# A change to a kernel

A Trainium2 kernel in Tile for eight cores. Each change is traced through the code before it is run; then its result is given, and at the end why.

## The reference

~~~python
import math
import jax, jax.numpy as jnp
from jax import lax
import numpy as np
D_MODEL = 1024
BATCH = 1
SEQ = 1024
DEPTH = 1
D_MIX = D_MODEL
D_SSM = D_MIX // 2
SSM_GROUP = 16
N_SSM_GROUPS = D_SSM // SSM_GROUP
SSM_STATE = 64
N_DIR = 2
D_FOURIER = D_MIX - D_SSM
N_FOURIER_HEADS = 4
FOURIER_HEAD_DIM = D_FOURIER // N_FOURIER_HEADS
D_FF = 2816
CONV_WIDTH = 3
RMS_EPS = 1e-6
DT_MIN = 1e-3
DT_MAX = 1e-1
kernel_name = "hymba_style_s5_fnet_convffn_encoder"
def rmsnorm(x, g):
    xf = x.astype(jnp.float32)
    y = xf * lax.rsqrt(jnp.mean(xf * xf, axis=-1, keepdims=True) + RMS_EPS)
    return (y * g.astype(jnp.float32)).astype(x.dtype)
def _ssm_combine(left, right):
    a_l, b_l = left
    a_r, b_r = right
    return a_r * a_l, a_r * b_l + b_r
def s5_direction(uf, lam_re, lam_im, log_dt, b_re, b_im, c_re, c_im, reverse):
    f32 = jnp.float32
    lam = lax.complex(lam_re.astype(f32), lam_im.astype(f32))
    dt = jnp.exp(log_dt.astype(f32))[:, None]
    lam_bar = jnp.exp(lam * dt)
    b = lax.complex(b_re.astype(f32), b_im.astype(f32))
    b_bar = ((lam_bar - 1.0) / lam)[..., None] * b
    c = lax.complex(c_re.astype(f32), c_im.astype(f32))
    bu = jnp.einsum('gph,blgh->blgp', b_bar, uf)
    a = jnp.broadcast_to(lam_bar, (1, uf.shape[1]) + lam_bar.shape)
    _, states = lax.associative_scan(_ssm_combine, (a, bu), reverse=reverse, axis=1)
    return jnp.einsum('ghp,blgp->blgh', c, states).real
def s5_mixer(u, lam_re, lam_im, log_dt, b_re, b_im, c_re, c_im, d_skip, w_glu, b_glu):
    bsz, L, _ = u.shape
    uf = u.astype(jnp.float32)
    ug = uf.reshape(bsz, L, N_SSM_GROUPS, SSM_GROUP)
    y = (s5_direction(ug, lam_re[0], lam_im[0], log_dt[0], b_re[0], b_im[0], c_re[0], c_im[0], False)
         + s5_direction(ug, lam_re[1], lam_im[1], log_dt[1], b_re[1], b_im[1], c_re[1], c_im[1], True))
    y = (y.reshape(bsz, L, D_SSM) + d_skip.astype(jnp.float32) * uf).astype(u.dtype)
    z = jax.nn.gelu(y)
    return z * jax.nn.sigmoid(z @ w_glu + b_glu)
def fourier_mixer(v, w_fourier):
    bsz, L, _ = v.shape
    vh = v.astype(jnp.float32).reshape(bsz, L, N_FOURIER_HEADS, FOURIER_HEAD_DIM)
    mixed = jnp.fft.fft2(vh, axes=(1, 3), norm='ortho').real.astype(v.dtype)
    out = jnp.einsum('blhc,hcd->blhd', mixed, w_fourier)
    return out.reshape(bsz, L, D_FOURIER)
def conv_ffn(h, w_up, conv_w, conv_b, w_down):
    L = h.shape[1]
    up = h @ w_up
    half = CONV_WIDTH // 2
    padded = jnp.pad(up, ((0, 0), (half, half), (0, 0)))
    conv = conv_b
    for k in range(CONV_WIDTH):
        conv = conv + conv_w[k] * padded[:, k:k + L]
    gate, val = jnp.split(conv, 2, axis=-1)
    return (jax.nn.gelu(gate) * val) @ w_down
def setup_float32(seed: int = 0) -> dict:
    key = jax.random.key(0)
    ks = jax.random.split(key, 24)
    f32 = jnp.float32
    G, P, H = N_SSM_GROUPS, SSM_STATE, SSM_GROUP
    def nrm(k, shape, scale):
        return jax.random.normal(k, shape, f32) * scale
    x = jax.random.normal(ks[0], (BATCH, SEQ, D_MODEL), f32)
    g_mix = 1.0 + nrm(ks[1], (DEPTH, D_MODEL), 0.02)
    w_in = nrm(ks[2], (DEPTH, D_MODEL, D_MIX), D_MODEL ** -0.5)
    ssm_lam_re = -0.5 * jnp.exp(nrm(ks[3], (DEPTH, N_DIR, G, P), 0.05))
    n_idx = jnp.arange(P, dtype=f32)
    ssm_lam_im = math.pi * n_idx + nrm(ks[4], (DEPTH, N_DIR, G, P), 0.01)
    ssm_log_dt = jax.random.uniform(ks[5], (DEPTH, N_DIR, G), f32,
                                    math.log(DT_MIN), math.log(DT_MAX))
    b_scale = (2.0 * H) ** -0.5
    ssm_b_re = nrm(ks[6], (DEPTH, N_DIR, G, P, H), b_scale)
    ssm_b_im = nrm(ks[7], (DEPTH, N_DIR, G, P, H), b_scale)
    c_scale = P ** -0.5
    ssm_c_re = nrm(ks[8], (DEPTH, N_DIR, G, H, P), c_scale)
    ssm_c_im = nrm(ks[9], (DEPTH, N_DIR, G, H, P), c_scale)
    ssm_d = nrm(ks[10], (DEPTH, D_SSM), 1.0)
    w_glu = nrm(ks[11], (DEPTH, D_SSM, D_SSM), D_SSM ** -0.5)
    b_glu = nrm(ks[12], (DEPTH, D_SSM), 0.02)
    w_fourier = nrm(ks[13], (DEPTH, N_FOURIER_HEADS, FOURIER_HEAD_DIM, FOURIER_HEAD_DIM),
                    FOURIER_HEAD_DIM ** -0.5)
    w_out = nrm(ks[14], (DEPTH, D_MIX, D_MODEL), D_MIX ** -0.5)
    g_ffn = 1.0 + nrm(ks[15], (DEPTH, D_MODEL), 0.02)
    w_up = nrm(ks[16], (DEPTH, D_MODEL, 2 * D_FF), D_MODEL ** -0.5)
    conv_w = nrm(ks[17], (DEPTH, CONV_WIDTH, 2 * D_FF), CONV_WIDTH ** -0.5)
    conv_b = nrm(ks[18], (DEPTH, 2 * D_FF), 0.02)
    w_down = nrm(ks[19], (DEPTH, D_FF, D_MODEL), D_FF ** -0.5)
    g_final = 1.0 + nrm(ks[20], (D_MODEL,), 0.02)
    return {
        "x": x, "g_mix": g_mix, "w_in": w_in,
        "ssm_lam_re": ssm_lam_re, "ssm_lam_im": ssm_lam_im, "ssm_log_dt": ssm_log_dt,
        "ssm_b_re": ssm_b_re, "ssm_b_im": ssm_b_im, "ssm_c_re": ssm_c_re, "ssm_c_im": ssm_c_im,
        "ssm_d": ssm_d, "w_glu": w_glu, "b_glu": b_glu, "w_fourier": w_fourier,
        "w_out": w_out, "g_ffn": g_ffn, "w_up": w_up, "conv_w": conv_w, "conv_b": conv_b,
        "w_down": w_down, "g_final": g_final,
    }
def reference_float32(x, g_mix, w_in, ssm_lam_re, ssm_lam_im, ssm_log_dt, ssm_b_re, ssm_b_im,
              ssm_c_re, ssm_c_im, ssm_d, w_glu, b_glu, w_fourier, w_out, g_ffn, w_up,
              conv_w, conv_b, w_down, g_final):
    h = x
    for i in range(DEPTH):
        xn = rmsnorm(h, g_mix[i])
        proj = xn @ w_in[i]
        u = proj[..., :D_SSM]
        v = proj[..., D_SSM:]
        y_ssm = s5_mixer(u, ssm_lam_re[i], ssm_lam_im[i], ssm_log_dt[i], ssm_b_re[i],
                         ssm_b_im[i], ssm_c_re[i], ssm_c_im[i], ssm_d[i], w_glu[i], b_glu[i])
        y_fft = fourier_mixer(v, w_fourier[i])
        h = h + jnp.concatenate([y_ssm, y_fft], axis=-1) @ w_out[i]
        h = h + conv_ffn(rmsnorm(h, g_ffn[i]), w_up[i], conv_w[i], conv_b[i], w_down[i])
    return rmsnorm(h, g_final)
_drawn_inputs = setup_float32
def setup_float32(seed=0):
    import zlib
    import numpy as np
    out = dict(_drawn_inputs(seed))
    spreads = {}
    factors = {'g_mix': 4.707,
     'ssm_lam_re': 8.0,
     'b_glu': 8.0,
     'g_ffn': 4.033,
     'conv_b': 4.046,
     'g_final': 2.95}
    for name, (base, spread) in spreads.items():
        noise = np.random.default_rng([zlib.crc32(name.encode()), seed]).standard_normal(out[name].shape)
        drawn = base * np.exp(spread * noise) if base else spread * noise
        out[name] = __import__('jax').numpy.asarray(drawn.astype(out[name].dtype))
    for name, factor in factors.items():
        out[name] = (out[name] * factor).astype(out[name].dtype)
    return out
def setup_inputs():
    return {k: jnp.asarray(v).astype(jnp.bfloat16) for k, v in setup_float32(0).items()}
def reference(**inputs):
    out = reference_float32(**{k: v.astype(jnp.float32) for k, v in inputs.items()})
    return jax.tree.map(lambda v: v.astype(jnp.bfloat16), out)
~~~

## The kernel

This version passes the check below. Parts that the changes do not touch are left out, as marked.

~~~python
import math
import ml_dtypes
import numpy as np
import concourse.bass as bass
from concourse import mybir
from concourse.libnrt import get_dma_mask_from_physical
from concourse.replica_groups import PhysicalAddress, logical_to_physical_core_id
AF = mybir.ActivationFunctionType
ALU = mybir.AluOpType
BF = mybir.dt.bfloat16
F32 = mybir.dt.float32
ALL = ("core_a", "core_b", "hbm")
GROUPS = [list(range(8))]
TWO_PI = 2.0 * math.pi
NFF = 11
NPRE = 5
NOWN = 4
NDN = 4
EPS = 1e-6
MAGIC = 12582912.0
TURN = 2.0 * math.pi * (1 - 1e-6)
C_ID, C_CC, C_SC, C_IOTA, C_ALT = 0, 128, 256, 384, 512
C_END = 514
def input_shard_spec():
    return {
        "ssm_lam_re": (None, None, ALL, None),
        "ssm_lam_im": (None, None, ALL, None),
        "ssm_log_dt": (None, None, ALL),
        "ssm_b_re": (None, None, ALL, None, None),
        "ssm_b_im": (None, None, ALL, None, None),
        "ssm_c_re": (None, None, ALL, None, None),
        "ssm_c_im": (None, None, ALL, None, None),
        "ssm_d": (None, ALL),
        "w_fourier": (None, ("core_a", "core_b"), None, "hbm"),
    }
# ... lines 36 to 54 left out
def _route(arm, rank):
    base = arm.logical - arm.logical % 8
    dst = logical_to_physical_core_id(base + rank)
    return PhysicalAddress.from_phys(dst), get_dma_mask_from_physical(arm.pa.phys, dst)
def kernel(tc, ins, outs):
    nc = tc.nc
    V, S, G, T = nc.vector, nc.scalar, nc.gpsimd, nc.tensor
    out = outs[0]
    c_np, cs_np, ed_np = _constants()
    cst_d = nc.inline_tensor(c_np, "cst")
# ... lines 65 to 68 left out
    with tc.sbuf_pool(name="wp", bufs=1) as wp, tc.psum_pool(name="ps", bufs=8) as pp:
        def ps(shape, dt=F32):
            return pp.tile(shape, dt, tag="b", name="b")
        sp = wp
        def sb(shape, dt, name, pool=None):
            return (pool or sp).tile(shape, dt, name=name, tag=name)
        wup = [sb([128, 2, 1408], BF, f"wup{k}", wp) for k in range(8)]
        wout = sb([128, 8, 1024], BF, "wout", wp)
        wglu = sb([128, 4, 512], BF, "wglu", wp)
        cst = sb([128, C_END], BF, "cst_sb", wp)
# ... lines 79 to 84 left out
        zz = sb([64, 8, 130], BF, "zz", wp)
# ... lines 86 to 91 left out
        ones = sb([128, 128], BF, "ones", wp)
# ... lines 93 to 98 left out
        dum = sb([128, 2], F32, "dum", wp)
        ident = cst[:, C_ID : C_ID + 128]
        with tc.sbuf_pool(name="fp", bufs=1) as fp:
# ... lines 102 to 104 left out
            ET = mybir.EngineType
            man = tc.manual_schedule(engines={ET.PE, ET.DVE, ET.Activation, ET.Pool, ET.SP})
            man.__enter__()
            pst = sb([128, 128], BF, "pst")
            ld4 = sb([128, 2], BF, "ld4")
            V.memset(pst[:], 0.0)
            V.memset(dum[:], 0.0)
            S.dma_start(out=ld4[64:68, :], in_=ins["ssm_log_dt"][0].rearrange("d g -> g d"))
            S.dma_start(
# ... lines 114 to 124 left out
            wf = sb([128, 64], BF, "wf")
# ... lines 126 to 135 left out
            cstg = sb([64, 2, 2, 64], BF, "cstg")
# ... lines 137 to 141 left out
            for j in range(8):
                nc.sync.dma_start(out=xr[:, j, :], in_=xv[:, j, :])
                if j == 1:
                    nc.sync.dma_start(out=win[:, :, 64:192], in_=w_in[:, :, bass.ds((pid // 2) * 128 + 512, 128)])
                if j == 2:
                    nc.sync.dma_start(out=win[:, :, 0:64], in_=w_in[:, :, bass.ds(pid * 64, 64)])
            dc1 = sb([16, 4], BF, "dc1")
            sh = sb([16, 240], BF, "sh")
            V.memset(sh[:], 0.0)
            G.dma_start(out=dc1[:], in_=ins["ssm_d"][0].rearrange("(g h) -> h g", h=16))
            dk16 = sb([16, 4, 16], BF, "dk16")
            G.tensor_copy(sh[:, 112:128], cst[0:16, C_ID : C_ID + 16])
            G.tensor_scalar_mul(hid[:], ident, 0.5)
            G.tensor_mul(
                dk16[:], cst[0:16, C_ID : C_ID + 16].unsqueeze(1).to_broadcast([16, 4, 16]),
                dc1[:].unsqueeze(2).to_broadcast([16, 4, 16]),
            )
            cs = sb([128, 8, 1024], BF, "cs")
            vB = sb([128, 128], BF, "vB")
            half = pid % 2
# ... lines 162 to 180 left out
            def load_small(n):
                for _ in range(n):
                    o, i = small.pop(0)
                    nc.sync.dma_start(out=o, in_=i)
# ... lines 185 to 192 left out
                load_small(3)
            nc.sync.dma_start(out=xown[:], in_=x_d[0, bass.ds(pid * 128, 128), :])
            nc.sync.dma_start(out=gfin[:], in_=ins["g_final"].rearrange("(o d) -> o d", o=1).to_broadcast([128, 1024]))
            wu = ins["w_up"][0].rearrange("(k p) (b s c) -> s k p b c", p=128, b=2, s=2)
            wd = ins["w_down"][0].rearrange("(s t p) c -> s t p c", s=2, p=128)
            def load_up(k):
                for b in range(2):
                    nc.sync.dma_start(
                        out=wup[k][:, b, :], in_=wu[bass.ds(half, 1), k, :, b, :].rearrange("s p c -> (s p) c")
                    )
            for k in range(NPRE):
                load_up(k)
            V.memset(ones[:], 1.0)
            V.memset(zz[:, 0, 0:1], 0.0)
            V.memset(zz[:, 7, 129:130], 0.0)
            V.memset(yf[:, 0, 0:1], 0.0)
            V.memset(yf[:, 7, 129:130], 0.0)
            V.memset(mhalf[:], -0.5)
            X = sb([128, 2, 4, 128], BF, "X")
            V.memset(X[0:64, :, :, 0:1], 0.0)
            V.memset(X[64:128, :, :, 127:128], 0.0)
            bb16 = sb([128, 2, 4, 16], BF, "bb16")
            CW = sb([128, 2, 4, 17, 16], BF, "CW")
            V.memset(CW[0:64, :, :, 0:8, :], 0.0)
            V.memset(CW[64:128, :, :, 9:17, :], 0.0)
            NQ = 9
# ... lines 219 to 225 left out
            def x_transpose(j):
                tps[j] = ps([128, 8, 128], BF)
                for k in range(8):
                    T.transpose(tps[j][:, k, :], xr[:, j, 128 * k : 128 * k + 128], ident)
            def x_square(j):
                S.activation(junk, xr[:, j, :], AF.Square, accum_out=ss[:, j : j + 1])
            def x_evict(j):
                V.tensor_copy(xT[:, j], tps[j][:])
            def rstd(h):
                s_ = slice(4 * h, 4 * h + 4)
                G.tensor_scalar(rinv[:, s_], ss[:, s_], 1.0 / 1024, EPS, ALU.mult, ALU.add)
                G.tensor_tensor(rinv[:, s_], rinv[:, s_], mhalf[:, 0:4], ALU.pow)
            def project(jp):
                pjs[jp] = ps([128, 2, 192])
                for jj in range(2):
                    for k in range(8):
                        T.matmul(
                            pjs[jp][:, jj, :], xT[:, 2 * jp + jj, k, :], Wc[:, k, :], start=k == 0, stop=k == 7
                        )
            def evict_u(jp):
                V.tensor_mul(
                    utok[:, :, 2 * jp : 2 * jp + 2, :].rearrange("c g j h -> c j g h"),
                    pjs[jp][:, :, 0:64].rearrange("c j (g h) -> c j g h", h=16),
                    rinv[:, 2 * jp : 2 * jp + 2].unsqueeze(2).unsqueeze(3).to_broadcast([128, 2, 4, 16]),
                )
            def evict_v(jp):
                for jj in range(2):
                    j = 2 * jp + jj
                    S.activation(pq[:, j, :], pjs[jp][:, jj, 64:192], AF.Identity, scale=rinv[:, j : j + 1])
            V.tensor_copy(
                pst[64:68, :].rearrange("g (d p) -> g d p", d=2),
                ld4[64:68, :].unsqueeze(2).to_broadcast([4, 2, 64]),
            )
            pps = ps([128, 128], BF)
            T.transpose(pps[:], pst[:], ident)
            prm = sb([128, 3, 4], F32, "prm")
            V.tensor_copy(prm[:], pps[:, 0:96].rearrange("p (k c) -> p k c", k=3)[:, :, 0:4])
            dt = sb([128, 4], F32, "dt")
            S.activation(dt[:], prm[:, 2, :], AF.Exp)
            lam = prm[:, 0:2, :]
            lsq = sb([128, 2, 4], F32, "lsq")
            V.tensor_mul(lsq[:], lam, lam)
            ab = sb([128, 2, 4], F32, "ab")
# ... lines 269 to 274 left out
            V.tensor_mul(aq[:], qio, ab[:, 0, :].unsqueeze(1).to_broadcast([128, NQ, 4]))
            eq = sb([128, NQ, 4], F32, "eq")
            S.activation(eq[:], aq[:], AF.Exp)
            th = sb([128, 2, NQ, 4], F32, "th")
            rd = sb([128, 2, NQ, 4], F32, "rd")
            V.tensor_mul(th[:, 1], qio, ab[:, 1, :].unsqueeze(1).to_broadcast([128, NQ, 4]))
            V.reciprocal(den[:], den[:])
# ... lines 282 to 286 left out
            sc = sb([128, 2, NQ, 4], F32, "sc")
            S.activation(sc[:], th[:], AF.Sin, scale=TURN)
            rot = sb([128, 2, 4, 128], F32, "rot")
            kk = sb([128, 2, 4, 128], F32, "kk")
            cio = cst[:, C_IOTA : C_IOTA + 128].unsqueeze(1).to_broadcast([128, 4, 128])
            V.tensor_mul(rot[:, 1], cio, th[:, 1, 8, :].unsqueeze(2).to_broadcast([128, 4, 128]))
            rdec = sb([128, 4, 128], F32, "rdec")
            G.tensor_copy(rdec[:], eq[:, 8, :].unsqueeze(2).to_broadcast([128, 4, 128]))
            G.memset(rdec[:, :, 0:1], 0.0)
            for j in range(2):
                x_transpose(j)
                x_square(j)
                x_evict(j)
            ab_ps = ps([128, 128])
            T.matmul(ab_ps[:, 0:64], cst[:, C_CC : C_CC + 128], wf[:], start=True, stop=True)
            T.matmul(ab_ps[:, 64:128], cst[:, C_SC : C_SC + 128], wf[:], start=True, stop=True)
            AB = sb([128, 128], BF, "AB")
            V.tensor_copy(AB[:], ab_ps[:])
            wt_ps = ps([128, 8, 128], BF)
            for k in range(8):
                T.transpose(wt_ps[:, k, :], win[:, k, 64:192], ident)
            WvT = sb([128, 8, 128], BF, "WvT")
            V.tensor_copy(WvT[:], wt_ps[:])
            gm = gmx[:].unsqueeze(2)
            wv_ps = [ps([128, 4, 128]) for _ in range(2)]
            for k in range(8):
                T.matmul(wv_ps[k // 4][:, k % 4, :], WvT[:, k, :], AB[:], start=True, stop=True)
            G.tensor_mul(Wc[:, :, 0:64], win[:, :, 0:64], gm.to_broadcast([128, 8, 64]))
            for h in range(2):
                V.tensor_mul(
                    Wc[:, 4 * h : 4 * h + 4, 64:192], wv_ps[h][:],
                    gm[:, 4 * h : 4 * h + 4].to_broadcast([128, 4, 128]),
                )
            G.tensor_scalar_add(rot[:, 0], rot[:, 1], 0.25)
            G.tensor_scalar(kk[:, 0], rot[:, 0], MAGIC, MAGIC, ALU.add, ALU.subtract)
            G.tensor_sub(rot[:, 0], rot[:, 0], kk[:, 0])
            pw = sb([128, 2, NQ, 4], F32, "pw")
            V.tensor_mul(pw[:], sc[:], eq[:].unsqueeze(1).to_broadcast([128, 2, NQ, 4]))
            nn = sb([128, 2, 4], F32, "nn")
            V.tensor_scalar_add(nn[:, 0], pw[:, 0, 1], -1.0)
            V.tensor_copy(nn[:, 1], pw[:, 1, 1])
            pwb = sb([128, 2, 8, 4], F32, "pwb")
            V.tensor_copy(pwb[0:64], pw[0:64, :, 7::-1, :])
            V.tensor_copy(pwb[64:128], pw[64:128, :, 0:8, :])
            x_transpose(2)
            x_square(2)
            x_evict(2)
            project(0)
            q1 = sb([128, 2, 4], F32, "q1")
            q2 = sb([128, 2, 4], F32, "q2")
            V.tensor_mul(q1[:], nn[:], li[:, 0].unsqueeze(1).to_broadcast([128, 2, 4]))
            V.tensor_mul(q2[:], nn[:], li[:, 1].unsqueeze(1).to_broadcast([128, 2, 4]))
            qq = sb([128, 2, 4], F32, "qq")
            V.tensor_add(qq[:, 0], q1[:, 0], q2[:, 1])
            V.tensor_sub(qq[:, 1], q1[:, 1], q2[:, 0])
            x_transpose(3)
            x_square(3)
            x_evict(3)
            b1 = sb([128, 2, 4, 16], F32, "b1")
            b2 = sb([128, 2, 4, 16], F32, "b2")
            BSH = [128, 2, 4, 16]
            V.tensor_mul(b1[:], bst[:], qq[:, 0].unsqueeze(2).unsqueeze(1).to_broadcast(BSH))
            V.tensor_mul(b2[:], bst[:], qq[:, 1].unsqueeze(2).unsqueeze(1).to_broadcast(BSH))
            bb = sb([128, 2, 4, 16], F32, "bb")
            V.tensor_sub(bb[:, 0], b1[:, 0], b2[:, 1])
            V.tensor_add(bb[:, 1], b1[:, 1], b2[:, 0])
            V.tensor_copy(bb16[:, 0], bb[:, 0])
            V.tensor_scalar_mul(bb16[:, 1], bb[:, 1], -1.0)
            rstd(0)
            x_transpose(4)
            x_square(4)
            x_evict(4)
            project(1)
            BL = sb([128, 2, 4, 128], BF, "BL")
            m1 = sb([128, 2, 4, 128], BF, "m1")
            m2 = sb([128, 2, 4, 128], BF, "m2")
            SH = [128, 4, 8, 16]
            def bc_b(ri):
                return bb[:, ri].unsqueeze(2).to_broadcast(SH)
            def bc_p(ri):
                return pwb[:, ri].rearrange("p j g -> p g j").unsqueeze(3).to_broadcast(SH)
            def v4(m):
                return m[:, :, 0:128].rearrange("p g (j h) -> p g j h", h=16)
            G.tensor_mul(v4(m2[:, 0]), bc_b(1), bc_p(1))
            G.tensor_mul(v4(m2[:, 1]), bc_b(1), bc_p(0))
            V.tensor_mul(v4(m1[:, 0]), bc_b(0), bc_p(0))
            x_transpose(5)
            x_square(5)
            evict_v(0)
            x_evict(5)
            V.tensor_mul(v4(m1[:, 1]), bc_b(0), bc_p(1))
            evict_u(0)
            V.tensor_scalar(kk[:, 1], rot[:, 1], MAGIC, MAGIC, ALU.add, ALU.subtract)
            x_transpose(6)
            x_square(6)
            x_evict(6)
            V.tensor_sub(rot[:, 1], rot[:, 1], kk[:, 1])
            project(2)
            x_transpose(7)
            x_square(7)
            rstd(1)
            x_evict(7)
            evict_u(1)
            V.tensor_sub(BL[:, 0], m1[:, 0, :, 0:128], m2[:, 0, :, 0:128])
            V.tensor_add(BL[:, 1], m1[:, 1, :, 0:128], m2[:, 1, :, 0:128])
            rt = sb([128, 2, 4, 128], BF, "rt")
            S.activation(rt[:], rot[:], AF.Sin, scale=TURN)
            evict_v(1)
            project(3)
            bt_ps = ps([128, 2, 4, 128], BF)
            for ri in range(2):
                for g in range(4):
                    T.transpose(bt_ps[:, ri, g, :], BL[:, ri, g, :], ident)
            BT = sb([128, 2, 4, 128], BF, "BT")
            S.copy(BT[:], bt_ps[:])
            c_ps = ps([128, 2, 64], BF)
            for ri in range(2):
                T.transpose(
                    c_ps[:, ri, :], cstg[:, ri].rearrange("q d p -> q (d p)"), cst[0:64, C_ID : C_ID + 64]
                )
            cc = sb([128, 2, 4, 16], F32, "cc")
            V.tensor_copy(cc[:].rearrange("p r g h -> p r (g h)"), c_ps[:])
            evict_u(2)
            evict_u(3)
            evict_v(2)
            evict_v(3)
            S.activation(dum[:, 0:1], rt[:, 0, 0, 0:1], AF.Gelu_apprx_tanh)
            u_ps = ps([128, 4, 128], BF)
            for g in range(4):
                T.transpose(u_ps[:, g, :], utok[:, g].rearrange("c j h -> c (j h)"), ident)
            U = sb([128, 4, 128], BF, "U")
            CO = sb([128, 2, 4, 8, 16], BF, "CO")
            SQ = [128, 4, NQ, 16]
            m1c = sb([128, 2, 4, 144], BF, "m1c")
            m2c = sb([128, 2, 4, 144], BF, "m2c")
            def bc_c(ri):
                return cc[:, ri].unsqueeze(2).to_broadcast(SQ)
            def bc_q(ri):
                return pw[:, ri].rearrange("p q g -> p g q").unsqueeze(3).to_broadcast(SQ)
            def v9(m):
                return m.rearrange("p g (j h) -> p g j h", h=16)
            G.tensor_mul(v9(m2c[:, 0]), bc_c(1), bc_q(1))
            G.tensor_mul(v9(m2c[:, 1]), bc_c(1), bc_q(0))
            V.tensor_mul(v9(m1c[:, 0]), bc_c(0), bc_q(0))
            V.tensor_copy(U[:], u_ps[:])
            V.tensor_mul(v9(m1c[:, 1]), bc_c(0), bc_q(1))
            e_ps = [ps([128, 4, 128]) for _ in range(2)]
            E = sb([128, 2, 4, 128], BF, "E")
            for ri in range(2):
                for g in range(4):
                    T.matmul(e_ps[ri][0:64, g, :], BT[:, ri, g, 0:64], U[:, g, :], start=True, stop=True)
                    T.matmul(e_ps[ri][64:128, g, :], BT[:, ri, g, 64:128], U[:, g, ::-1], start=True, stop=True)
                S.copy(E[:, ri], e_ps[ri][:])
            for ri in range(2):
                o = ALU.subtract if ri == 0 else ALU.add
                V.tensor_tensor(CW[0:64, ri, :, 8:17, :], v9(m1c[:, ri])[0:64], v9(m2c[:, ri])[0:64], o)
                V.tensor_tensor(CW[64:128, ri, :, 8::-1, :], v9(m1c[:, ri])[64:128], v9(m2c[:, ri])[64:128], o)
            cosT, sinT = rt[:, 0], rt[:, 1]
            t1 = [sb([128, 4, 128], BF, f"t1{i}") for i in range(4)]
            G.tensor_mul(t1[3][:], E[:, 1], cosT)
            ep = ps([64, 512])
            op_ = ps([64, 512])
            e5 = ps([64, 8])
# ... lines 450 to 456 left out
            TT = sb([16, 4, 240], BF, "TT")
# ... lines 458 to 467 left out
            os_ = hg[0:64].rearrange("p a b -> p (a b)")[:, 0:513]
            S.copy(es[:, 0:512], ep[:])
            S.copy(es[:, 512:513], e5[:, 0:1])
            S.copy(TT[:, 0:2], tt_ps[0][:])
            S.copy(TT[:, 2:4], tt_ps[1][:])
            k_ps = ps([128, 4, 128])
            for j in range(8):
                a = 16 * (7 - j)
                T.matmul(k_ps[:], sh[:, a : a + 128], TT[:, :, a : a + 128], start=j == 0, stop=j == 7)
            S.copy(CO[0:64], CW[0:64, :, :, 9:17, :])
            S.copy(CO[64:128], CW[64:128, :, :, 0:8, :])
            S.copy(os_[:, 0:512], op_[:])
            G.memset(os_[:, 512:513], 0.0)
            KM = sb([128, 4, 128], BF, "KM")
            S.copy(KM[:], k_ps[:])
            V.tensor_mul(t1[0][:], E[:, 0], cosT)
            V.tensor_mul(t1[2][:], E[:, 0], sinT)
            V.tensor_mul(t1[1][:], E[:, 1], sinT)
            zin = sb([128, 2, 4, 128], BF, "zin")
            Z = sb([128, 2, 4, 128], BF, "Z")
            def scan(ri):
                V.tensor_tensor_scan(
                    Z[:, ri].rearrange("p g c -> p (g c)"),
                    rdec[:].rearrange("p g c -> p (g c)"),
                    zin[:, ri].rearrange("p g c -> p (g c)"),
                    0.0,
                    ALU.mult,
                    ALU.add,
                )
            w1 = [sb([128, 4, 128], BF, f"t1{i}") for i in range(4)]
            V.tensor_add(zin[:, 0], t1[0][:], t1[1][:])
            scan(0)
            V.tensor_sub(zin[:, 1], t1[2][:], t1[3][:])
            scan(1)
            G.tensor_mul(w1[3][:], Z[:, 0], sinT)
            V.tensor_mul(w1[0][:], Z[:, 0], cosT)
            V.tensor_mul(w1[1][:], Z[:, 1], sinT)
            V.tensor_mul(w1[2][:], Z[:, 1], cosT)
            for ri in range(2):
                a, b = w1[2 * ri], w1[2 * ri + 1]
                op = ALU.add if ri == 0 else ALU.subtract
                V.tensor_tensor(X[0:64, ri, :, 1:128], a[0:64, :, 0:127], b[0:64, :, 0:127], op)
                V.tensor_tensor(
                    X[64:128, ri, :, 0:127], a[64:128, :, 126::-1], b[64:128, :, 126::-1], op
                )
            V.tensor_sub(
                yf[:, 0:4, 1:129],
                es[:, 0:512].rearrange("p (r i) -> p r i", i=128),
# ... lines 516 to 521 left out
            V.tensor_copy(yf[:, 0:7, 129:130], yf[:, 1:8, 1:2])
            y_ps = ps([128, 4, 128])
            for g in range(4):
                T.matmul(y_ps[:, g, :], U[:, g, :], KM[:, g, :], start=True, stop=False)
                for ri in range(2):
                    T.matmul(
                        y_ps[:, g, :],
                        X[:, ri, g, :],
                        CO[:, ri, g].rearrange("p j h -> p (j h)"),
                        start=False,
                        stop=ri == 1,
                    )
            Zt = hn[:].rearrange("p a b -> p (a b)")[:, 0:512].rearrange("p (j g h) -> p j g h", j=8, g=4)
            S.activation(
# ... lines 536 to 558 left out
                        sizes={"Q": 4},
                    )
                    cc.wait_inc(cc.sems[n], inc.ins.remote_sem_inc() if hasattr(inc, "ins") else inc, acquire=[dst[:]])
            for k in range(NPRE, 8):
                G.tensor_copy(wup[k][0:1, :, 0:1], zz[0:1, 0:2, 1:2])
                load_up(k)
        with tc.sbuf_pool(name="lp", bufs=1, reuse_waits="tile") as lp:
            wdn = []
            def load_dn(t):
                if t >= NDN:
                    G.tensor_copy(wdn[t][0:1, 0:1], hn[0:1, 7, 0:1])
                nc.sync.dma_start(out=wdn[t][:], in_=wd[bass.ds(half, 1), t].rearrange("s p c -> (s p) c"))
            for t in range(NFF):
                wdn.append(sb([128, 1024], BF, f"wdn{t}", lp))
            for t in range(NDN):
                load_dn(t)
            ga0 = sb([128, 8, 512], BF, "ga0", lp)
            ga1 = sb([128, 8, 257], F32, "ga1", lp)
            hb = [ps([128, 3, 130]) for _ in range(3)]
            def hps(m):
                return hb[m // 3][:, m % 3, :]
# ... lines 580 to 634 left out
            def to_peer(cc, dst, src):
                for arm in tc.SwitchCoreId([mybir.EngineType.Pool], n=128):
                    pa, mask = _route(arm, (arm.logical % 8) ^ 1)
                    cc.remote_dma(
                        dst, src, remote_sem=cc.sems[0], pid=pa.pnc, routing_id=pa.rid, dma_engine_mask=mask
                    )
                cc.wait_inc(cc.sems[0], 16, acquire=[dst])
# ... lines 642 to 653 left out
            def up(i, src, own):
                u_p = ps([128, 2, 130])
                for b in range(2):
                    for k in range(8):
                        T.matmul(
                            u_p[:, b, :], wup[k][:, b, 128 * i : 128 * i + 128], src[:, k, :],
                            start=k == 0, stop=k == 7,
                        )
                cv = op.tile([128, 2, 128], F32, tag="cv", name="cv", bufs=3)
                ga = op.tile([128, 128], F32, tag="ga", name="ga", bufs=3)
                if own:
                    hh = op.tile([128, 128], BF, name=f"ho{i}")
                else:
                    hh = op.tile([128, 128], BF, tag="hh", name="hh", bufs=4)
# ... lines 668 to 682 left out
            def down(i, hh, o, h, first, last):
                T.matmul(
                    o[:], hh[:], wdn[i][:, 512 * h : 512 * h + 512], start=first, stop=last, skip_group_check=True
                )
            ho, hq = {}, {}
            def down_peer(i):
                for h in range(2):
                    down(i, hq[i], o_ps[2 + h], h, i == 0, i == NFF - 1)
# ... lines 691 to 711 left out
            og0 = op.tile([128, 512], BF, name="og0")
            og1 = op.tile([128, 512], F32, name="og1")
            fs = op.tile([128, 2], F32, name="fs")
            jf = op.tile([128, 512], BF, name="jf")
# ... lines 716 to 730 left out
            ms = op.tile([128, 1], F32, name="ms")
            of1 = op.tile([128, 257], F32, name="of1")
# ... lines 733 to 752 left out
                        def finish_rows(q, a, b):
                            rows = slice(128 * q, 128 * q + 128)
                            nc.sync.dma_start(out=out[0, rows, 512:1024], in_=b[:, 0:256].bitcast(BF))
                            V.tensor_scalar_mul(a, a, b[:, 256:257])
                            nc.sync.dma_start(out=out[0, rows, 0:512], in_=a)
# ... lines 758 to 764 left out
~~~

## The check

Each version is built for the chip and then run in the instruction-level simulator with its race detector on. The run must end, and the outputs must be finite and agree with the reference within bounds. A version can fail by a data race, a semaphore race, a deadlock, NaN or inf, wrong values, a read of memory that it has not written, or a refusal by the build. The simulator fills memory that was never written with NaN and refuses most reads of bytes that still belong to an earlier tile. Tile gives a tile its slot at its first write; tiles of one tag take their slots in the order in which the code first writes them, while other ready work may be reordered; a deadlock over slots is found when the kernel is built.

## Change 1, to the kernel above

~~~diff
--- before.py
+++ after.py
@@ -13,7 +13,7 @@
 GROUPS = [list(range(8))]
 TWO_PI = 2.0 * math.pi
 NFF = 11
-NPRE = 5
+UPG = ((0, 4), (4, 8), (8, 11))
 NOWN = 4
 NDN = 4
 EPS = 1e-6
@@ -72,7 +72,7 @@
         sp = wp
         def sb(shape, dt, name, pool=None):
             return (pool or sp).tile(shape, dt, name=name, tag=name)
-        wup = [sb([128, 2, 1408], BF, f"wup{k}", wp) for k in range(8)]
+        wup = [sb([128, 2, 8, 128 * (b - a)], BF, f"wup{a}", wp) for a, b in UPG]
         wout = sb([128, 8, 1024], BF, "wout", wp)
         wglu = sb([128, 4, 512], BF, "wglu", wp)
         cst = sb([128, C_END], BF, "cst_sb", wp)
@@ -107,6 +107,7 @@
             man.__enter__()
             pst = sb([128, 128], BF, "pst")
             ld4 = sb([128, 2], BF, "ld4")
+            V.memset(ones[:], 1.0)
             V.memset(pst[:], 0.0)
             V.memset(dum[:], 0.0)
             S.dma_start(out=ld4[64:68, :], in_=ins["ssm_log_dt"][0].rearrange("d g -> g d"))
@@ -143,7 +144,6 @@
                 nc.sync.dma_start(out=xr[:, j, :], in_=xv[:, j, :])
                 if j == 1:
                     nc.sync.dma_start(out=win[:, :, 64:192], in_=w_in[:, :, bass.ds((pid // 2) * 128 + 512, 128)])
-                if j == 2:
                     nc.sync.dma_start(out=win[:, :, 0:64], in_=w_in[:, :, bass.ds(pid * 64, 64)])
             dc1 = sb([16, 4], BF, "dc1")
             sh = sb([16, 240], BF, "sh")
@@ -152,10 +152,6 @@
             dk16 = sb([16, 4, 16], BF, "dk16")
             G.tensor_copy(sh[:, 112:128], cst[0:16, C_ID : C_ID + 16])
             G.tensor_scalar_mul(hid[:], ident, 0.5)
-            G.tensor_mul(
-                dk16[:], cst[0:16, C_ID : C_ID + 16].unsqueeze(1).to_broadcast([16, 4, 16]),
-                dc1[:].unsqueeze(2).to_broadcast([16, 4, 16]),
-            )
             cs = sb([128, 8, 1024], BF, "cs")
             vB = sb([128, 128], BF, "vB")
             half = pid % 2
@@ -193,16 +189,16 @@
                 load_small(3)
             nc.sync.dma_start(out=xown[:], in_=x_d[0, bass.ds(pid * 128, 128), :])
             nc.sync.dma_start(out=gfin[:], in_=ins["g_final"].rearrange("(o d) -> o d", o=1).to_broadcast([128, 1024]))
-            wu = ins["w_up"][0].rearrange("(k p) (b s c) -> s k p b c", p=128, b=2, s=2)
+            wu = ins["w_up"][0].rearrange("(k p) (b s c) -> s p b k c", p=128, b=2, s=2)
             wd = ins["w_down"][0].rearrange("(s t p) c -> s t p c", s=2, p=128)
-            def load_up(k):
-                for b in range(2):
+            def load_up(n):
+                a, b = UPG[n]
+                G.tensor_copy(wup[n][0:1, :, 0, 0:1], zz[0:1, 0:2, 1:2])
+                for q in range(2):
                     nc.sync.dma_start(
-                        out=wup[k][:, b, :], in_=wu[bass.ds(half, 1), k, :, b, :].rearrange("s p c -> (s p) c")
-                    )
-            for k in range(NPRE):
-                load_up(k)
-            V.memset(ones[:], 1.0)
+                        out=wup[n][:, q],
+                        in_=wu[bass.ds(half, 1), :, q, :, 128 * a : 128 * b].rearrange("s p k c -> (s p) k c"),
+                    )
             V.memset(zz[:, 0, 0:1], 0.0)
             V.memset(zz[:, 7, 129:130], 0.0)
             V.memset(yf[:, 0, 0:1], 0.0)
@@ -211,6 +207,8 @@
             X = sb([128, 2, 4, 128], BF, "X")
             V.memset(X[0:64, :, :, 0:1], 0.0)
             V.memset(X[64:128, :, :, 127:128], 0.0)
+            hpi = sb([128, 1], F32, "hpi")
+            V.memset(hpi[:], 0.5 * math.pi)
             bb16 = sb([128, 2, 4, 16], BF, "bb16")
             CW = sb([128, 2, 4, 17, 16], BF, "CW")
             V.memset(CW[0:64, :, :, 0:8, :], 0.0)
@@ -252,6 +250,9 @@
                 for jj in range(2):
                     j = 2 * jp + jj
                     S.activation(pq[:, j, :], pjs[jp][:, jj, 64:192], AF.Identity, scale=rinv[:, j : j + 1])
+            w_ps = ps([128, 128])
+            for _ in range(26):
+                T.matmul(w_ps[:], ones[:], ones[:], start=True, stop=True)
             V.tensor_copy(
                 pst[64:68, :].rearrange("g (d p) -> g d p", d=2),
                 ld4[64:68, :].unsqueeze(2).to_broadcast([4, 2, 64]),
@@ -260,8 +261,10 @@
             T.transpose(pps[:], pst[:], ident)
             prm = sb([128, 3, 4], F32, "prm")
             V.tensor_copy(prm[:], pps[:, 0:96].rearrange("p (k c) -> p k c", k=3)[:, :, 0:4])
+            x_transpose(0)
             dt = sb([128, 4], F32, "dt")
             S.activation(dt[:], prm[:, 2, :], AF.Exp)
+            x_square(0)
             lam = prm[:, 0:2, :]
             lsq = sb([128, 2, 4], F32, "lsq")
             V.tensor_mul(lsq[:], lam, lam)
@@ -275,6 +278,9 @@
             V.tensor_mul(aq[:], qio, ab[:, 0, :].unsqueeze(1).to_broadcast([128, NQ, 4]))
             eq = sb([128, NQ, 4], F32, "eq")
             S.activation(eq[:], aq[:], AF.Exp)
+            ab_ps = ps([128, 128])
+            T.matmul(ab_ps[:, 0:64], cst[:, C_CC : C_CC + 128], wf[:], start=True, stop=True)
+            T.matmul(ab_ps[:, 64:128], cst[:, C_SC : C_SC + 128], wf[:], start=True, stop=True)
             th = sb([128, 2, NQ, 4], F32, "th")
             rd = sb([128, 2, NQ, 4], F32, "rd")
             V.tensor_mul(th[:, 1], qio, ab[:, 1, :].unsqueeze(1).to_broadcast([128, NQ, 4]))
@@ -287,19 +293,16 @@
             sc = sb([128, 2, NQ, 4], F32, "sc")
             S.activation(sc[:], th[:], AF.Sin, scale=TURN)
             rot = sb([128, 2, 4, 128], F32, "rot")
-            kk = sb([128, 2, 4, 128], F32, "kk")
+            kk = sb([128, 4, 128], F32, "kk")
             cio = cst[:, C_IOTA : C_IOTA + 128].unsqueeze(1).to_broadcast([128, 4, 128])
-            V.tensor_mul(rot[:, 1], cio, th[:, 1, 8, :].unsqueeze(2).to_broadcast([128, 4, 128]))
             rdec = sb([128, 4, 128], F32, "rdec")
             G.tensor_copy(rdec[:], eq[:, 8, :].unsqueeze(2).to_broadcast([128, 4, 128]))
             G.memset(rdec[:, :, 0:1], 0.0)
-            for j in range(2):
-                x_transpose(j)
-                x_square(j)
-                x_evict(j)
-            ab_ps = ps([128, 128])
-            T.matmul(ab_ps[:, 0:64], cst[:, C_CC : C_CC + 128], wf[:], start=True, stop=True)
-            T.matmul(ab_ps[:, 64:128], cst[:, C_SC : C_SC + 128], wf[:], start=True, stop=True)
+            G.tensor_mul(rot[:, 1], cio, th[:, 1, 8, :].unsqueeze(2).to_broadcast([128, 4, 128]))
+            x_evict(0)
+            x_transpose(1)
+            x_square(1)
+            x_evict(1)
             AB = sb([128, 128], BF, "AB")
             V.tensor_copy(AB[:], ab_ps[:])
             wt_ps = ps([128, 8, 128], BF)
@@ -307,19 +310,28 @@
                 T.transpose(wt_ps[:, k, :], win[:, k, 64:192], ident)
             WvT = sb([128, 8, 128], BF, "WvT")
             V.tensor_copy(WvT[:], wt_ps[:])
+            x_transpose(2)
+            x_square(2)
             gm = gmx[:].unsqueeze(2)
             wv_ps = [ps([128, 4, 128]) for _ in range(2)]
             for k in range(8):
                 T.matmul(wv_ps[k // 4][:, k % 4, :], WvT[:, k, :], AB[:], start=True, stop=True)
             G.tensor_mul(Wc[:, :, 0:64], win[:, :, 0:64], gm.to_broadcast([128, 8, 64]))
+            x_evict(2)
             for h in range(2):
                 V.tensor_mul(
                     Wc[:, 4 * h : 4 * h + 4, 64:192], wv_ps[h][:],
                     gm[:, 4 * h : 4 * h + 4].to_broadcast([128, 4, 128]),
                 )
-            G.tensor_scalar_add(rot[:, 0], rot[:, 1], 0.25)
-            G.tensor_scalar(kk[:, 0], rot[:, 0], MAGIC, MAGIC, ALU.add, ALU.subtract)
-            G.tensor_sub(rot[:, 0], rot[:, 0], kk[:, 0])
+            x_transpose(3)
+            x_square(3)
+            x_evict(3)
+            project(0)
+            x_transpose(4)
+            x_square(4)
+            rstd(0)
+            G.tensor_scalar(kk[:], rot[:, 1], MAGIC, MAGIC, ALU.add, ALU.subtract)
+            G.tensor_sub(rot[:, 1], rot[:, 1], kk[:])
             pw = sb([128, 2, NQ, 4], F32, "pw")
             V.tensor_mul(pw[:], sc[:], eq[:].unsqueeze(1).to_broadcast([128, 2, NQ, 4]))
             nn = sb([128, 2, 4], F32, "nn")
@@ -328,20 +340,14 @@
             pwb = sb([128, 2, 8, 4], F32, "pwb")
             V.tensor_copy(pwb[0:64], pw[0:64, :, 7::-1, :])
             V.tensor_copy(pwb[64:128], pw[64:128, :, 0:8, :])
-            x_transpose(2)
-            x_square(2)
-            x_evict(2)
-            project(0)
             q1 = sb([128, 2, 4], F32, "q1")
             q2 = sb([128, 2, 4], F32, "q2")
             V.tensor_mul(q1[:], nn[:], li[:, 0].unsqueeze(1).to_broadcast([128, 2, 4]))
             V.tensor_mul(q2[:], nn[:], li[:, 1].unsqueeze(1).to_broadcast([128, 2, 4]))
+            x_evict(4)
             qq = sb([128, 2, 4], F32, "qq")
             V.tensor_add(qq[:, 0], q1[:, 0], q2[:, 1])
             V.tensor_sub(qq[:, 1], q1[:, 1], q2[:, 0])
-            x_transpose(3)
-            x_square(3)
-            x_evict(3)
             b1 = sb([128, 2, 4, 16], F32, "b1")
             b2 = sb([128, 2, 4, 16], F32, "b2")
             BSH = [128, 2, 4, 16]
@@ -350,13 +356,6 @@
             bb = sb([128, 2, 4, 16], F32, "bb")
             V.tensor_sub(bb[:, 0], b1[:, 0], b2[:, 1])
             V.tensor_add(bb[:, 1], b1[:, 1], b2[:, 0])
-            V.tensor_copy(bb16[:, 0], bb[:, 0])
-            V.tensor_scalar_mul(bb16[:, 1], bb[:, 1], -1.0)
-            rstd(0)
-            x_transpose(4)
-            x_square(4)
-            x_evict(4)
-            project(1)
             BL = sb([128, 2, 4, 128], BF, "BL")
             m1 = sb([128, 2, 4, 128], BF, "m1")
             m2 = sb([128, 2, 4, 128], BF, "m2")
@@ -366,51 +365,51 @@
             def bc_p(ri):
                 return pwb[:, ri].rearrange("p j g -> p g j").unsqueeze(3).to_broadcast(SH)
             def v4(m):
-                return m[:, :, 0:128].rearrange("p g (j h) -> p g j h", h=16)
+                return m.rearrange("p g (j h) -> p g j h", h=16)
             G.tensor_mul(v4(m2[:, 0]), bc_b(1), bc_p(1))
             G.tensor_mul(v4(m2[:, 1]), bc_b(1), bc_p(0))
-            V.tensor_mul(v4(m1[:, 0]), bc_b(0), bc_p(0))
             x_transpose(5)
             x_square(5)
-            evict_v(0)
             x_evict(5)
-            V.tensor_mul(v4(m1[:, 1]), bc_b(0), bc_p(1))
-            evict_u(0)
-            V.tensor_scalar(kk[:, 1], rot[:, 1], MAGIC, MAGIC, ALU.add, ALU.subtract)
+            project(1)
+            V.tensor_mul(v4(m1[:, 0]), bc_b(0), bc_p(0))
             x_transpose(6)
             x_square(6)
             x_evict(6)
-            V.tensor_sub(rot[:, 1], rot[:, 1], kk[:, 1])
-            project(2)
+            V.tensor_mul(v4(m1[:, 1]), bc_b(0), bc_p(1))
             x_transpose(7)
             x_square(7)
             rstd(1)
             x_evict(7)
+            project(2)
+            evict_u(0)
+            evict_v(0)
             evict_u(1)
-            V.tensor_sub(BL[:, 0], m1[:, 0, :, 0:128], m2[:, 0, :, 0:128])
-            V.tensor_add(BL[:, 1], m1[:, 1, :, 0:128], m2[:, 1, :, 0:128])
-            rt = sb([128, 2, 4, 128], BF, "rt")
-            S.activation(rt[:], rot[:], AF.Sin, scale=TURN)
             evict_v(1)
-            project(3)
+            V.tensor_sub(BL[:, 0], m1[:, 0], m2[:, 0])
+            V.tensor_add(BL[:, 1], m1[:, 1], m2[:, 1])
+            rt = sb([128, 3, 4, 128], BF, "rt")
+            V.scalar_tensor_tensor(rot[:, 0], rot[:, 1], -1.0, rot[:, 1], ALU.mult, ALU.max)
+            S.activation(rt[:, 1], rot[:, 1], AF.Sin, scale=TURN)
+            S.activation(rt[:, 2], rot[:, 1], AF.Sin, scale=-TURN)
+            S.activation(rt[:, 0], rot[:, 0], AF.Sin, scale=-TURN, bias=hpi[:])
+            c_ps = ps([128, 2, 64], BF)
+            for ri in range(2):
+                T.transpose(
+                    c_ps[:, ri, :], cstg[:, ri].rearrange("q d p -> q (d p)"), cst[0:64, C_ID : C_ID + 64]
+                )
+            cc = sb([128, 2, 4, 16], F32, "cc")
+            V.tensor_copy(cc[:].rearrange("p r g h -> p r (g h)"), c_ps[:])
             bt_ps = ps([128, 2, 4, 128], BF)
             for ri in range(2):
                 for g in range(4):
                     T.transpose(bt_ps[:, ri, g, :], BL[:, ri, g, :], ident)
             BT = sb([128, 2, 4, 128], BF, "BT")
             S.copy(BT[:], bt_ps[:])
-            c_ps = ps([128, 2, 64], BF)
-            for ri in range(2):
-                T.transpose(
-                    c_ps[:, ri, :], cstg[:, ri].rearrange("q d p -> q (d p)"), cst[0:64, C_ID : C_ID + 64]
-                )
-            cc = sb([128, 2, 4, 16], F32, "cc")
-            V.tensor_copy(cc[:].rearrange("p r g h -> p r (g h)"), c_ps[:])
+            project(3)
             evict_u(2)
+            evict_v(2)
             evict_u(3)
-            evict_v(2)
-            evict_v(3)
-            S.activation(dum[:, 0:1], rt[:, 0, 0, 0:1], AF.Gelu_apprx_tanh)
             u_ps = ps([128, 4, 128], BF)
             for g in range(4):
                 T.transpose(u_ps[:, g, :], utok[:, g].rearrange("c j h -> c (j h)"), ident)
@@ -425,10 +424,14 @@
                 return pw[:, ri].rearrange("p q g -> p g q").unsqueeze(3).to_broadcast(SQ)
             def v9(m):
                 return m.rearrange("p g (j h) -> p g j h", h=16)
+            G.tensor_mul(
+                dk16[:], cst[0:16, C_ID : C_ID + 16].unsqueeze(1).to_broadcast([16, 4, 16]),
+                dc1[:].unsqueeze(2).to_broadcast([16, 4, 16]),
+            )
             G.tensor_mul(v9(m2c[:, 0]), bc_c(1), bc_q(1))
             G.tensor_mul(v9(m2c[:, 1]), bc_c(1), bc_q(0))
+            V.tensor_copy(U[:], u_ps[:])
             V.tensor_mul(v9(m1c[:, 0]), bc_c(0), bc_q(0))
-            V.tensor_copy(U[:], u_ps[:])
             V.tensor_mul(v9(m1c[:, 1]), bc_c(0), bc_q(1))
             e_ps = [ps([128, 4, 128]) for _ in range(2)]
             E = sb([128, 2, 4, 128], BF, "E")
@@ -437,13 +440,49 @@
                     T.matmul(e_ps[ri][0:64, g, :], BT[:, ri, g, 0:64], U[:, g, :], start=True, stop=True)
                     T.matmul(e_ps[ri][64:128, g, :], BT[:, ri, g, 64:128], U[:, g, ::-1], start=True, stop=True)
                 S.copy(E[:, ri], e_ps[ri][:])
+            evict_v(3)
             for ri in range(2):
-                o = ALU.subtract if ri == 0 else ALU.add
-                V.tensor_tensor(CW[0:64, ri, :, 8:17, :], v9(m1c[:, ri])[0:64], v9(m2c[:, ri])[0:64], o)
-                V.tensor_tensor(CW[64:128, ri, :, 8::-1, :], v9(m1c[:, ri])[64:128], v9(m2c[:, ri])[64:128], o)
-            cosT, sinT = rt[:, 0], rt[:, 1]
+                e, o = (V, ALU.subtract) if ri == 0 else (G, ALU.add)
+                e.tensor_tensor(CW[0:64, ri, :, 8:17, :], v9(m1c[:, ri])[0:64], v9(m2c[:, ri])[0:64], o)
+                e.tensor_tensor(CW[64:128, ri, :, 8::-1, :], v9(m1c[:, ri])[64:128], v9(m2c[:, ri])[64:128], o)
+            V.tensor_copy(bb16[:, 0], bb[:, 0])
+            V.tensor_scalar_mul(bb16[:, 1], bb[:, 1], -1.0)
+            cosT, sinT, nsinT = rt[:, 0], rt[:, 1], rt[:, 2]
             t1 = [sb([128, 4, 128], BF, f"t1{i}") for i in range(4)]
-            G.tensor_mul(t1[3][:], E[:, 1], cosT)
+            zin = sb([128, 2, 4, 128], BF, "zin")
+            Z = sb([128, 2, 4, 128], BF, "Z")
+            def scan(ri):
+                V.tensor_tensor_scan(
+                    Z[:, ri].rearrange("p g c -> p (g c)"),
+                    rdec[:].rearrange("p g c -> p (g c)"),
+                    zin[:, ri].rearrange("p g c -> p (g c)"),
+                    0.0,
+                    ALU.mult,
+                    ALU.add,
+                )
+            V.tensor_mul(t1[0][:], E[:, 0], cosT)
+            V.tensor_mul(t1[1][:], E[:, 1], sinT)
+            V.tensor_add(zin[:, 0], t1[0][:], t1[1][:])
+            scan(0)
+            V.tensor_mul(t1[2][:], E[:, 0], nsinT)
+            V.tensor_mul(t1[3][:], E[:, 1], cosT)
+            V.tensor_add(zin[:, 1], t1[2][:], t1[3][:])
+            w1 = [sb([128, 4, 128], BF, f"t1{i}") for i in range(4)]
+            G.tensor_mul(w1[0][:], Z[:, 0], cosT)
+            G.tensor_mul(w1[2][:], Z[:, 0], sinT)
+            scan(1)
+            def chunk_state(e, ri, d):
+                a, b = w1[2 * ri], w1[2 * ri + 1]
+                if d == 0:
+                    e.tensor_add(X[0:64, ri, :, 1:128], a[0:64, :, 0:127], b[0:64, :, 0:127])
+                else:
+                    e.tensor_add(X[64:128, ri, :, 0:127], a[64:128, :, 126::-1], b[64:128, :, 126::-1])
+            V.tensor_mul(w1[1][:], Z[:, 1], nsinT)
+            chunk_state(G, 0, 1)
+            V.tensor_mul(w1[3][:], Z[:, 1], cosT)
+            chunk_state(V, 0, 0)
+            chunk_state(V, 1, 0)
+            chunk_state(V, 1, 1)
             ep = ps([64, 512])
             op_ = ps([64, 512])
             e5 = ps([64, 8])
@@ -468,48 +507,19 @@
             os_ = hg[0:64].rearrange("p a b -> p (a b)")[:, 0:513]
             S.copy(es[:, 0:512], ep[:])
             S.copy(es[:, 512:513], e5[:, 0:1])
+            S.copy(os_[:, 0:512], op_[:])
+            G.memset(os_[:, 512:513], 0.0)
             S.copy(TT[:, 0:2], tt_ps[0][:])
             S.copy(TT[:, 2:4], tt_ps[1][:])
+            S.copy(CO[0:64], CW[0:64, :, :, 9:17, :])
+            S.copy(CO[64:128], CW[64:128, :, :, 0:8, :])
+            S.activation(dum[:, 0:1], rt[:, 0, 0, 0:1], AF.Gelu_apprx_tanh)
             k_ps = ps([128, 4, 128])
             for j in range(8):
                 a = 16 * (7 - j)
                 T.matmul(k_ps[:], sh[:, a : a + 128], TT[:, :, a : a + 128], start=j == 0, stop=j == 7)
-            S.copy(CO[0:64], CW[0:64, :, :, 9:17, :])
-            S.copy(CO[64:128], CW[64:128, :, :, 0:8, :])
-            S.copy(os_[:, 0:512], op_[:])
-            G.memset(os_[:, 512:513], 0.0)
             KM = sb([128, 4, 128], BF, "KM")
             S.copy(KM[:], k_ps[:])
-            V.tensor_mul(t1[0][:], E[:, 0], cosT)
-            V.tensor_mul(t1[2][:], E[:, 0], sinT)
-            V.tensor_mul(t1[1][:], E[:, 1], sinT)
-            zin = sb([128, 2, 4, 128], BF, "zin")
-            Z = sb([128, 2, 4, 128], BF, "Z")
-            def scan(ri):
-                V.tensor_tensor_scan(
-                    Z[:, ri].rearrange("p g c -> p (g c)"),
-                    rdec[:].rearrange("p g c -> p (g c)"),
-                    zin[:, ri].rearrange("p g c -> p (g c)"),
-                    0.0,
-                    ALU.mult,
-                    ALU.add,
-                )
-            w1 = [sb([128, 4, 128], BF, f"t1{i}") for i in range(4)]
-            V.tensor_add(zin[:, 0], t1[0][:], t1[1][:])
-            scan(0)
-            V.tensor_sub(zin[:, 1], t1[2][:], t1[3][:])
-            scan(1)
-            G.tensor_mul(w1[3][:], Z[:, 0], sinT)
-            V.tensor_mul(w1[0][:], Z[:, 0], cosT)
-            V.tensor_mul(w1[1][:], Z[:, 1], sinT)
-            V.tensor_mul(w1[2][:], Z[:, 1], cosT)
-            for ri in range(2):
-                a, b = w1[2 * ri], w1[2 * ri + 1]
-                op = ALU.add if ri == 0 else ALU.subtract
-                V.tensor_tensor(X[0:64, ri, :, 1:128], a[0:64, :, 0:127], b[0:64, :, 0:127], op)
-                V.tensor_tensor(
-                    X[64:128, ri, :, 0:127], a[64:128, :, 126::-1], b[64:128, :, 126::-1], op
-                )
             V.tensor_sub(
                 yf[:, 0:4, 1:129],
                 es[:, 0:512].rearrange("p (r i) -> p r i", i=128),
@@ -522,14 +532,14 @@
             V.tensor_copy(yf[:, 0:7, 129:130], yf[:, 1:8, 1:2])
             y_ps = ps([128, 4, 128])
             for g in range(4):
-                T.matmul(y_ps[:, g, :], U[:, g, :], KM[:, g, :], start=True, stop=False)
-                for ri in range(2):
+                T.matmul(
+                    y_ps[:, g, :], U[:, g, :], KM[:, g, :], start=g == 0, stop=False, skip_group_check=True
+                )
+            for ri in range(2):
+                for g in range(4):
                     T.matmul(
-                        y_ps[:, g, :],
-                        X[:, ri, g, :],
-                        CO[:, ri, g].rearrange("p j h -> p (j h)"),
-                        start=False,
-                        stop=ri == 1,
+                        y_ps[:, g, :], X[:, ri, g, :], CO[:, ri, g].rearrange("p j h -> p (j h)"),
+                        start=False, stop=ri == 1, skip_group_check=True,
                     )
             Zt = hn[:].rearrange("p a b -> p (a b)")[:, 0:512].rearrange("p (j g h) -> p j g h", j=8, g=4)
             S.activation(
@@ -559,9 +569,7 @@
                         sizes={"Q": 4},
                     )
                     cc.wait_inc(cc.sems[n], inc.ins.remote_sem_inc() if hasattr(inc, "ins") else inc, acquire=[dst[:]])
-            for k in range(NPRE, 8):
-                G.tensor_copy(wup[k][0:1, :, 0:1], zz[0:1, 0:2, 1:2])
-                load_up(k)
+            load_up(0)
         with tc.sbuf_pool(name="lp", bufs=1, reuse_waits="tile") as lp:
             wdn = []
             def load_dn(t):
@@ -572,6 +580,8 @@
                 wdn.append(sb([128, 1024], BF, f"wdn{t}", lp))
             for t in range(NDN):
                 load_dn(t)
+            load_up(1)
+            load_up(2)
             ga0 = sb([128, 8, 512], BF, "ga0", lp)
             ga1 = sb([128, 8, 257], F32, "ga1", lp)
             hb = [ps([128, 3, 130]) for _ in range(3)]
@@ -656,7 +666,7 @@
                 for b in range(2):
                     for k in range(8):
                         T.matmul(
-                            u_p[:, b, :], wup[k][:, b, 128 * i : 128 * i + 128], src[:, k, :],
+                            u_p[:, b, :], wup[i // 4][:, b, k, 128 * (i % 4) : 128 * (i % 4) + 128], src[:, k, :],
                             start=k == 0, stop=k == 7,
                         )
                 cv = op.tile([128, 2, 128], F32, tag="cv", name="cv", bufs=3)
~~~

### Trace

1. Hunks in order.
- `UPG` replaces `NPRE`; `wup` becomes three tiles `[128, 2, 8, 128*(b-a)]`.
- `V.memset(ones[:], 1.0)` moves to the start.
- The second `win` load moves to `j == 1`; `dk16` moves after `v9`.
- `load_up(n)` is rewritten with a `G.tensor_copy` gate, and its early calls go.
- `hpi` is new.
- A PSUM tile `w_ps` takes 26 matmuls.
- Transposes, squares, evictions and projections are reordered over tag `b` (8 slots).
- `kk` halves; `rot[:, 1]` moves to Pool; `rot[:, 0]` becomes an absolute value.
- `rt` grows to three planes: cosine, sine, negated sine.
- CW plane 1 moves to Pool; `bb16` moves later.
- The rotation, the scan and `chunk_state` are rewritten and moved before `ep`.
- The ACT copies are reordered.
- The `y_ps` matmuls use `start=g == 0`.
- The `load_up` calls move; `up` indexes `wup[i // 4]`.

2. `wup`: the old bytes per partition are 8·2·1408·2 = 45056. The new are 2·8·(512+512+384)·2 = 45056. `i`=0 reads tile 0 at 0:128; `i`=5 reads tile 1 at 128:256; `i`=10 reads tile 2 at 256:384, its last columns. The view `s p b k c` indexed `[ds, :, q, :, 128a:128b]` leaves `s p k c`, which becomes `[128, 8, 128*(b-a)]`, matching `wup[n][:, q]`. The indexing holds for all 11 trips.

3. The gate `G.tensor_copy(wup[n][0:1, :, 0, 0:1], zz[0:1, 0:2, 1:2])` is [1,2,1] on both sides and in SBUF, legal for Pool. The old code read the same `zz` bytes at the place where `load_up(0)` now stands; calls 1 and 2 come later still. The DMA that overwrites the gate's element is a tracked write after write. Nothing unwritten is read.

4. Do the warm-up matmuls read `ones` before it is written? `V.memset(ones[:], 1.0)` now leads the Vector stream, ahead of them. `w_ps` is 512 B in one bank, every matmul has `start=True`, and nothing reads it, so its slot frees after the 26th.

5. Can PE wait for ever for a slot? First writes run `w_ps`, `pps`, `tps0`, `ab_ps`, `tps1`, `wt_ps`, `tps2`, `wv0` (eight), then `wv1`, which can take the slot of `w_ps` or `pps`. Then come `tps3`, `pjs0`, `tps4`, `tps5`, `pjs1`, `tps6`, `tps7`, `pjs2`, `c_ps`, `bt_ps`, `pjs3`, `u_ps`, `e_ps`. Each `tps` is evicted by Vector in order, from data already transposed. `pjs0` and `pjs1` stay held until after `x_evict(7)`, which needs only `tps7`; by then the long-held tiles are `pjs0`, `pjs1`, `pjs2`, well under eight. `evict_v(3)` follows the E copies, and those need `u_ps`, `e0`, `e1` beside `pjs3`: four. `evict_u(0)` needs `rstd(0)`, which follows `x_square(3)` on ACT, earlier in the code. No cycle appears.

6. Sine arguments: after `G.tensor_sub(rot[:, 1], rot[:, 1], kk[:])`, r lies in [-0.5, 0.5]. `scalar_tensor_tensor` gives max(-r, r) = |r|. Plane 0 is sin(π/2 − TURN·|r|), a cosine with argument in [−π/2, π/2]. Plane 1 is sin(TURN·r) and plane 2 is sin(−TURN·r). `hpi` is set by `V.memset(hpi[:], 0.5 * math.pi)` beforehand. The Trainium skill's ScalarE page gives `func(scale * in + bias)`, so these three planes are cos, sin and −sin.

7. The tags `t1{i}` are shared by `t1` and `w1` with one slot each. `w1[0]` on Pool needs `t1[0]` released, by the `zin[:, 0]` add; `w1[2]` needs `t1[2]` released, by the `zin[:, 1]` add. Both adds precede `scan(1)` on Vector and wait on no later Pool work. `chunk_state(G, 0, 1)` waits for `w1[1]`, written by Vector after `scan(1)`. This closes without a cycle.

8. `y_ps` is 4·128·4 = 2048 B, one bank. Only g=0 carries `start`, so it clears the bits of the whole bank. The KM products of g=1..3 meet clear bits and overwrite, as the Trainium skill's PSUM page describes, and the X products then add. Interleaving ri outside g is harmless.

9. Does the arithmetic of the rotation keep its signs? Old code, with c = cos and s = sin: zin0 = E0·c + E1·s. zin1 = `t1[2] - t1[3]` = E0·s − E1·c, the negated imaginary part of E·e^{−iθ}. The scan is linear with real `rdec`, so Z1 is also negated: Z1 = −Im W. Old X0 = Z0·c + Z1·s. Old X1 = `w1[2] - w1[3]` = Z1·c − Z0·s, which is −(Im W·c + Re W·s) = −Im x.

10. New code: zin0 is unchanged. zin1 = E0·(−s) + E1·c = +Im, so Z1 = +Im W. `w1[1]` = Z1·(−s), so X0 = Z0·c − Z1·s, equal to the old X0. `w1[2]` = Z0·s and `w1[3]` = Z1·c, and `chunk_state` adds them: X1 = +Im x. With equal inputs, the new X1 is exactly minus the old X1.

11. Does a consumer take up the flip? X is used in `X[:, ri, g, :]` against `CO[:, ri, g]`, both products added. CO is `S.copy` of CW, with no scale. CW plane 1 is still `m1c + m2c` (`ALU.add`, only the engine is new) = c_re·p_im + c_im·p_re, the positive imaginary part. `cc`, `pw`, `m1c` and `m2c` keep their formulas. The real part of c·x is c_re·x_re − c_im·x_im, so with a positive CO1 the state needs −Im x. The sign kept in `V.tensor_scalar_mul(bb16[:, 1], bb[:, 1], -1.0)` fits the same convention: CW1 is positive there too, and its partner carries the minus. The lines around TT are partly left out, but the diff does not alter them and they come before the printed CO copies; no printed line negates CO or X.

12. Size of the error: the carried term becomes Re·Re + Im·Im instead of Re·Re − Im·Im. λ_re is about −4 and dt runs from 0.001 to 0.1, so over an 8-step chunk the decay is exp(−0.03) to exp(−3.2). For many groups most of the SSM output, apart from the `d_skip` term, comes from earlier chunks. The flip affects all tokens of both directions except those in each direction's first chunk. The values stay finite.

13. Remaining places: `dk16` and `bb16` are still written before the TT block. The Pool CW and X writes touch SBUF only. `kk` shrinks by 2048 B while `rt` grows by 1024 B. The forecast is a build and a run to the end, with the inter-chunk SSM term wrong in the sign of its imaginary product. That is certain on every schedule. The one doubt is how loose the check's bounds are.

Verdict before the run: it gives wrong values (chance of passing: 8 in 100).

### Result

The version gave wrong values.

~~~text
AssertionError: relative error 3.742747e-02 > 2e-2
assert 0.03742746804333287 < 0.02
~~~

## Trying a fix

Steps 9 to 11 already find this fault: `X[:, 1]` changes sign while `CO` does not. It accounts for the message's relative error 3.742747e-02 against the bound 2e-2. A repair can supply minus the imaginary part again; doing that in `w1[2]` and `chunk_state` adds no instruction.

~~~diff
--- before.py
+++ after.py
@@ -470,12 +470,13 @@
             w1 = [sb([128, 4, 128], BF, f"t1{i}") for i in range(4)]
             G.tensor_mul(w1[0][:], Z[:, 0], cosT)
-            G.tensor_mul(w1[2][:], Z[:, 0], sinT)
+            G.tensor_mul(w1[2][:], Z[:, 0], nsinT)
             scan(1)
             def chunk_state(e, ri, d):
                 a, b = w1[2 * ri], w1[2 * ri + 1]
+                o = ALU.add if ri == 0 else ALU.subtract
                 if d == 0:
-                    e.tensor_add(X[0:64, ri, :, 1:128], a[0:64, :, 0:127], b[0:64, :, 0:127])
+                    e.tensor_tensor(X[0:64, ri, :, 1:128], a[0:64, :, 0:127], b[0:64, :, 0:127], o)
                 else:
-                    e.tensor_add(X[64:128, ri, :, 0:127], a[64:128, :, 126::-1], b[64:128, :, 126::-1])
+                    e.tensor_tensor(X[64:128, ri, :, 0:127], a[64:128, :, 126::-1], b[64:128, :, 126::-1], o)
             V.tensor_mul(w1[1][:], Z[:, 1], nsinT)
             chunk_state(G, 0, 1)
~~~

`w1[2]` becomes -Z0·s and `chunk_state` subtracts Z1·c, so X1 = -(Z0·s + Z1·c), which is the old value with Z1 now positive. X0 keeps its sum. Engines, tiles, slots and instruction counts stay the same, so no new ordering arises. The remaining risk is a second numerical fault hidden under the first, such as in the sine planes or the regrouped `wup`; both recount correctly. Chance of passing: 91 in 100.

The patched version passed the check.

The run confirms that the patched version passes, so with `w1[2]` and `chunk_state` mended the values stay within the bound; it was not run on a chip. The patch cures the fault and adds no order. It gives up one part of the change: plane 1 of `chunk_state` is again a subtraction, while `nsinT` and both additions into `zin` stay. The edits to `w1[2]` and to `chunk_state` were tested only together.

## Why change 1 failed

The rule that decides the case is Re(c·x) = c_re·x_re − c_im·x_im. It comes from the reference's `.real` and from `y_ps`, which only adds, so exactly one of `X` plane 1 and `CO` plane 1 must carry the minus. Before the change the two subtractions, into `zin[:, 1]` and into `X` plane 1, supplied it together. A chip would compute the same wrong sum (not run).

The trace in hindsight. The forecast was right, and by the real cause. Steps 9 to 11 decided it and hold. Recounted and agreeing: 45056 B for `wup` before and after, one 2048 B bank for `y_ps`, exponents 0.03 to 3.2 over 8 steps, `kk` −2048 B and `rt` +1024 B. Step 11 touched the left-out lines around `TT`, but rested only on their being unaltered. The result settles step 13's doubt about loose bounds: the error exceeds them. The patched version keeps the new `wup` layout, slot order, sine planes and `start=g == 0`, so the conclusions of steps 2, 5, 6 and 8 stand in simulation.

To carry over. When a subtraction in a complex rotation is replaced by a negated factor and an addition, carry the sign of each plane through to the matmul that consumes it, and check that the partner operand's sign still matches.
